# A change to a kernel

A Trainium2 kernel in Tile. Each change is traced through the code before it is run; then its result is given, and at the end why.

## The inputs

From the reference program:

~~~python
D_MODEL = 2048
BATCH = 1
SEQ = 256
DEPTH = 1
PLE_DIM = 256
ATTN_HEADS = 16
ATTN_KV_HEADS = 4
ATTN_HEAD_DIM = 64
ATTN_GROUP = ATTN_HEADS // ATTN_KV_HEADS
ATTN_Q_WIDTH = ATTN_HEADS * ATTN_HEAD_DIM
ATTN_KV_WIDTH = ATTN_KV_HEADS * ATTN_HEAD_DIM
WINDOW = 128
ATTN_BLOCK = 128
ROPE_THETA = 10000.0
HGRN_WIDTH = D_MODEL // 2
HGRN_EXPAND = 128
HGRN_HEADS = HGRN_WIDTH // HGRN_EXPAND
HGRN_DK = HGRN_EXPAND
HGRN_DV = HGRN_WIDTH // HGRN_HEADS
HGRN_CHUNK = 64
D_FF = ((8 * D_MODEL + 3 * 256 - 1) // (3 * 256)) * 256
RMS_EPS = 1e-6
IN_SIZES = (ATTN_Q_WIDTH, ATTN_KV_WIDTH, ATTN_KV_WIDTH,
            HGRN_HEADS * HGRN_DK, HGRN_HEADS * HGRN_DK, HGRN_HEADS * HGRN_DV, HGRN_HEADS * HGRN_DV,
            D_MODEL, D_MODEL)
IN_WIDTH = sum(IN_SIZES)
DEPTH_2 = 2
D_FOURIER = D_MODEL // 2
FOURIER_GROUPS = 8
FOURIER_GROUP_DIM = D_FOURIER // FOURIER_GROUPS
V_HEAD_DIM = 128
D_ATTN = D_MODEL // 2
N_HEADS = D_ATTN // V_HEAD_DIM
QK_NOPE_DIM = 128
def setup_inputs(seed=0):
    out = dict(first_inputs(seed))
    for name, value in second_inputs(seed + 1).items():
        if name != "x":
            out[name + "_2"] = value
    return out
def setup_inputs(seed=0):
    import zlib
    import numpy as np
    out = dict(_drawn_inputs(seed))
    spreads = {}
    factors = {'attn_sinks': 3.077,
     'hgrn_gnorm': 3.795,
     'g_mix_post': 3.887,
     'g_ffn_pre': 3.934,
     'g_ffn_post': 5.387,
     'g_ple_pre': 8.0,
     'g_ple_post': 5.672,
     'b_ada_2': 8.0,
     'q_norm_2': 8.0,
     'w_q_b_2': 4.884,
     'kv_norm_2': 8.0}
    for name, (base, spread) in spreads.items():
        noise = np.random.default_rng([zlib.crc32(name.encode()), seed]).standard_normal(out[name].shape)
        drawn = base * np.exp(spread * noise) if base else spread * noise
        out[name] = __import__('jax').numpy.asarray(drawn.astype(out[name].dtype))
    for name, factor in factors.items():
        out[name] = (out[name] * factor).astype(out[name].dtype)
    return out
~~~

## The kernel

This version passes the check below. Parts that the changes do not touch are left out, as marked.

~~~python
import math
from collections import deque
import concourse.bass as bass
import concourse.tile as tile
from concourse import mybir
F32 = mybir.dt.float32
F32R = mybir.dt.float32r
I32 = mybir.dt.int32
U8 = mybir.dt.uint8
BF16 = mybir.dt.bfloat16
AF = mybir.ActivationFunctionType
ALU = mybir.AluOpType
AX = mybir.AxisListType
P = 128
EPS = 1e-6
D = 2048
D_FF = 5632
NEG = -1e30
LEVELS = (64, 32, 16, 8, 4, 2, 1)
ALPHA = (2 * 2) ** 0.25
RAW = 3
RING = 8
CAPS = (8, 8, 8, 8)
TAILS = (4, 4, 4, 4)
HEADS = (8, 8, 8, 8)
PAGES = 46
TMPS = 9
MS_BANKS = 4
BACK = 0.3
LOOK = 0.2
GRACE = 0.25
STAG = 0.0
BLOCK = 0.1
SLACK = (3.0, 8.0)
ADA_DT = 6.0
class Clock:
    LAT = {"PE": 0.2, "DVE": 0.13, "ACT": 0.17, "POOL": 0.1, "DMA": 2.0}
    def __init__(self):
        self.t = dict.fromkeys(self.LAT, 0.0)
        self.fin = self.dep = 0.0
        self.last = self.first = None
        self.ops = 0
    def begin(self, ready):
        self.fin = self.dep = ready
        self.last = self.first = None
        self.ops = 0
    def op(self, eng, dur):
        s = max(self.t[eng], self.dep if eng == self.last else self.fin)
        self.t[eng] = s + dur
        self.fin = max(self.fin, s + dur + self.LAT[eng])
        self.last = eng
        self.first = self.first or eng
        self.ops += 1
class Eng:
    def __init__(self, clock, eng, name):
        self._c, self._e, self._n = clock, eng, name
    def __getattr__(self, op):
        f = getattr(self._e, op)
        def g(*a, **kw):
            self._c.op(self._n, self.cost(op, a, kw))
            return f(*a, **kw)
        setattr(self, op, g)
        return g
    def cost(self, op, a, kw):
        def size(ap):
            return math.prod(ap.shape[1:])
        if self._n == "PE":
            if op == "transpose":
                return 0.109
            n = size(a[2])
            return max(n, 256) / 2400 if a[2].dtype == F32R else max(4 * n / 2400, 0.03)
        n = size(a[0])
        if self._n == "DVE":
            if op == "reciprocal":
                return 0.07 + n * 8 / 960
            if op in ("tensor_reduce", "bn_stats", "bn_aggr"):
                return 0.07 + size(a[1]) / 960
            if op == "tensor_tensor_scan":
                return 0.07 + n * 2 / 960
            fast = op == "memset" or (op in ("tensor_scalar", "tensor_copy") and a[1].space != bass.MemoryType.PSUM
                                      and a[0].space != bass.MemoryType.PSUM)
            return 0.07 + n / (1920 if fast else 960)
        if self._n == "ACT":
            ptr = sum(kw.get(k) is not None and not isinstance(kw[k], float) for k in ("bias", "scale"))
            return 0.19 + n / 1200 + 0.09 * ptr
        if self._n == "POOL":
            return 0.47
        return n * P * 4 / 360e3
class Timed:
    def __init__(self, nc, clock):
        self.tensor = Eng(clock, nc.tensor, "PE")
        self.vector = Eng(clock, nc.vector, "DVE")
        self.scalar = Eng(clock, nc.scalar, "ACT")
        self.gpsimd = Eng(clock, nc.gpsimd, "POOL")
        self.sync = Eng(clock, nc.sync, "DMA")
class Act:
    def __init__(self, nkt, name):
        n = (nkt + 3) // 4
        self.name = name
        self.hi = [None] * n
        self.lo = [None] * n
        self.ready = {}
class CB:
    def __init__(self, w, c0, n, nk, act, evac, head=0, tail=0, pre=None):
        self.w, self.c0, self.n, self.nk = w, c0, n, nk
        self.act, self.evac, self.head, self.tail, self.pre = act, evac, head, tail, pre
        self.ps = [None, None]
        self.cap = RING
class Task:
    def __init__(self, gen, ready, prio, seq):
        self.gen, self.ready, self.prio, self.seq = gen, ready, prio, seq
    def point(self):
        g = self.gen
        while g.gi_yieldfrom is not None:
            g = g.gi_yieldfrom
        return g.gi_code, g.gi_frame.f_lasti
class Kern:
    def __init__(self, tc, pools, a, out, dbg):
        self.tc = tc
        self.c = Clock()
        self.nc = Timed(tc.nc, self.c)
        self.a, self.out, self.dbg_fn = a, out, dbg
        self.cpool, self.pgp, self.tmp_p, self.smp, self.psp, self.msp, self.dramp = pools
        self.free, self.lanes, self.seq = [], {}, 0
        self.bank = [0.0] * MS_BANKS
        self.tmps = TMPS
        self.chunks, self.raw, self.spl = [], {}, {}
        self.n_load = self.n_copy = self.n_sub = 0
        self.use, self.due = 0.0, []
        self.engine = {}
        self.raw_free = deque([0.0] * RAW)
        self.hl_free = deque()
        self.live, self.cap = 0, RING
        self.mm_free = deque([0.0] * 4)
        self.horizon = 0.0
    def pg(self, name, shape=(P, 1024), dt=F32):
        return self.pgp.tile(list(shape), dt, tag="pg", name=name)
    def can_tmp(self, n=1):
        return self.tmps >= n
    def tmp(self, name, shape=(P, 512), dt=F32):
        assert self.tmps > 0, name
        self.tmps -= 1
        return self.tmp_p.tile(list(shape), dt, tag="tmp", name=name)
    def drop(self, n=1):
        self.tmps += n
    def sm(self, name, n):
        return self.smp.tile([P, n], F32, tag=f"sm{n}", name=name)
    def const(self, name, shape, dt=F32):
        return self.cpool.tile(list(shape), dt, name=name, tag=name)
    def ms_free(self, n=1, tmps=0):
        now = max(self.c.t["PE"], self.horizon)
        return len(self.bank) >= n and sorted(self.bank)[n - 1] <= now and self.tmps >= tmps
    def ms(self, name, shape=(P, 512)):
        self.bank.sort()
        t = self.bank.pop(0)
        self.c.dep = max(self.c.dep, t)
        self.c.fin = max(self.c.fin, t)
        return self.msp.tile(list(shape), F32, tag="ms", name=name)
    def rel(self, n=1):
        self.bank += [self.c.fin] * n
    def dbg(self, name, ap):
        if self.dbg_fn:
            self.dbg_fn(self.tc.nc, name, ap)
    def plan(self, cbs):
        t = 0.0
        for cb in cbs:
            cb.first = len(self.chunks)
            nkc = cb.nk // 2
            hd = min(cb.head, nkc)
            mid = max(hd, nkc - cb.tail)
            cb.seq = [(kc, (h,), h == 1) for h in range(2) for kc in range(hd)]
            cb.seq += [(kc, (0, 1), True) for kc in range(hd, mid)]
            cb.seq += [(kc, (h,), h == 1) for h in range(2) for kc in range(mid, nkc)]
            due = {}
            for kc, hs, _ in cb.seq:
                due.setdefault(kc, t)
                t += len(hs) * 6 * cb.n / 2400
            for kc in range(nkc):
                self.chunks.append((cb, kc))
                self.due.append(due[kc])
    def load_ahead(self):
        while self.n_load < len(self.chunks) and self.raw_free:
            cb, kc = self.chunks[self.n_load]
            t = self.pg("raw", (P, 2, 512))[:, :, :cb.n]
            src = cb.w[kc * 256:(kc + 1) * 256, cb.c0:cb.c0 + cb.n]
            self.c.begin(self.raw_free.popleft())
            self.nc.sync.dma_start(t, src.rearrange("(k p) n -> p k n", p=P))
            self.raw[self.n_load] = t, self.c.fin
            self.n_load += 1
    def copy_ready(self):
        i = self.n_copy
        if i >= self.n_load or self.live >= self.cap:
            return None
        return max(self.raw[i][1], self.hl_free[0] if self.hl_free else 0.0)
    def copy_next(self):
        i = self.n_copy
        n = self.chunks[i][0].n
        self.c.begin(self.copy_ready())
        if self.hl_free:
            self.hl_free.popleft()
        self.live += 1
        wh, wl = [self.pg("wh", (P, 2, 512), F32R)[:, :, :n] for _ in range(2)]
        self.nc.scalar.copy(wh, self.raw[i][0])
        self.spl[i] = [wh, wl, self.c.fin]
        self.n_copy += 1
    def sub_next(self):
        i = self.n_sub
        wh, wl, t = self.spl[i]
        self.c.begin(t)
        self.nc.vector.tensor_tensor(wl, self.raw.pop(i)[0], wh.bitcast(F32), op=ALU.subtract)
        self.raw_free.append(self.c.fin)
        self.spl[i][2] = self.c.fin
        self.n_sub += 1
        self.load_ahead()
    def urgency(self, i):
        slack = self.due[i] - self.use
        return 0.5 if slack < SLACK[0] else 1.7 if slack < SLACK[1] else 2.5
    def spawn(self, gen, lane=None, prio=2, ready=None):
        t = Task(gen, self.c.fin if ready is None else ready, prio, self.seq)
        self.seq += 1
        if lane is None:
            self.free.append(t)
        else:
            self.lanes.setdefault(lane, deque()).append(t)
    def tasks(self):
        return self.free + [q[0] for q in self.lanes.values() if q]
    def advance(self, t):
        self.c.begin(t.ready)
        at = t.point()
        try:
# ... lines 231 to 247 left out
    def side(self, until=None):
        now = (self.c.t["PE"] if until is None else until) + LOOK
        self.horizon = now
        c = self.c
# ... lines 252 to 285 left out
    def wait(self, cond):
        now = self.c.t["PE"]
        n = 0
        while not cond():
            self.side(now)
            now += 0.1
            n += 1
            if n > 20000:
                raise RuntimeError("work is missing")
    def hold(self, cond):
        if not cond():
            c = self.c
            was = c.fin, c.dep, c.last, c.ops
            self.wait(cond)
            c.fin, c.dep, c.last, c.ops = was
    def want_tmp(self, n=1):
        self.hold(lambda: self.tmps >= n)
    def need(self, act, g, h):
        if (g, h) not in act.ready:
            self.wait(lambda: (g, h) in act.ready)
        self.c.t["PE"] = max(self.c.t["PE"], act.ready[g, h])
    def visit(self, cb, kc, halves, last):
# ... lines 308 to 312 left out
        for h in halves:
            if cb.ps[h] is None:
                cb.ps[h] = self.psp.tile([P, 512], F32, tag="mm", name="mm")
# ... lines 316 to 319 left out
            for k in range(2):
# ... lines 321 to 331 left out
                if kt == cb.nk - 1:
# ... lines 333 to 335 left out
                    if cb.tail:
                        self.spawn(e, None, h)
                    else:
                        for _ in e:
# ... lines 340 to 345 left out
    def evac(self, gen):
        if gen is not None:
            yield from gen
        self.mm_free.append(self.c.fin)
    def run_cb(self, cb):
        self.cap = cb.cap
        if cb.pre:
            self.c.begin(self.c.t["PE"])
            cb.pre()
        for kc, hs, last in cb.seq:
            self.visit(cb, kc, hs, last)
    def act_slices(self, act, g, h, n=4):
        if act.hi[g] is None:
            act.hi[g] = self.pg(act.name + "h", (P, 4, 256), F32R)
            act.lo[g] = self.pg(act.name + "l", (P, 4, 256), F32R)
        s = slice(h * P, (h + 1) * P)
        return act.hi[g][:, :n, s], act.lo[g][:, :n, s]
    def transposes(self, pt, src):
        n = src.shape[-1] // P
        for i in range(n):
            self.nc.tensor.transpose(pt[:, i, :], src[:, i * P:(i + 1) * P], self.ident)
# ... lines 367 to 392 left out
    def square(self, acc, src):
        j = self.tmp_p.tile([P, 512], BF16, tag="junk", name="junk", bufs=2)[:, :src.shape[-1]]
        self.nc.scalar.activation(j, src, AF.Square, accum_out=acc)
    def rstd(self, ss, n, width):
        nc = self.nc
        t = self.sm("rs", 2)
        nc.vector.tensor_reduce(t[:, 0:1], ss, axis=AX.X, op=ALU.add)
        nc.vector.tensor_scalar(t[:, 0:1], t[:, 0:1], 1.0 / width, EPS, op0=ALU.mult, op1=ALU.add)
        nc.gpsimd.tensor_tensor(t[:, 1:2], t[:, 0:1], self.mhalf, op=ALU.pow)
        return t[:, 1:2]
    def ln_stats(self, st):
        nc = self.nc
        t = self.sm("ln", 5)
        nc.vector.bn_aggr(t[:, 0:2], st)
        nc.vector.tensor_scalar(t[:, 2:3], t[:, 1:2], EPS, None, op0=ALU.add)
        nc.gpsimd.tensor_tensor(t[:, 3:4], t[:, 2:3], self.mhalf, op=ALU.pow)
        nc.vector.scalar_tensor_tensor(t[:, 4:5], t[:, 0:1], -1.0, t[:, 3:4], op0=ALU.mult, op1=ALU.mult)
        return t[:, 3:4], t[:, 4:5]
    def rope(self, dst, src, cos, sin):
        nc = self.nc
        n = src.shape[1]
        cb = cos[:, None, None, :].to_broadcast([P, n, 2, 32])
        sb = sin[:, None, :].to_broadcast([P, n, 32])
        ta, tb = [self.tmp_p.tile([P, 8, 2, 32], F32, tag="rope", name="ra", bufs=2)[:, :n] for _ in range(2)]
        nc.vector.tensor_tensor(ta, src, cb, op=ALU.mult)
        nc.vector.tensor_tensor(tb[:, :, 0], src[:, :, 1], sb, op=ALU.mult)
        nc.vector.tensor_tensor(tb[:, :, 1], src[:, :, 0], sb, op=ALU.mult)
        nc.vector.tensor_tensor(dst[:, :, 0], ta[:, :, 0], tb[:, :, 0], op=ALU.subtract)
        nc.vector.tensor_tensor(dst[:, :, 1], ta[:, :, 1], tb[:, :, 1], op=ALU.add)
    def bcast(self, dst, row):
        self.nc.sync.dma_start(dst, row.to_broadcast([P, row.shape[-1]]))
    def setup(self, act):
# ... lines 425 to 436 left out
        def vec(name):
            nc.sync.dma_start(rows[self.vr[name], :], a[name].rearrange("l (t p) -> (l t) p", p=P))
        def xload(h):
            for j in range(4):
                nc.sync.dma_start(self.xp[j][:, h, :], a["x"][0, h * P:(h + 1) * P, j * 512:(j + 1) * 512])
# ... lines 442 to 470 left out
        def rest():
# ... lines 472 to 496 left out
            yield from self.setup_rope()
        self.spawn(rest())
    def col(self, name, n=None, off=0):
        s = self.vr[name]
        return self.cols[:, s.start + off:(s.start + off + n) if n else s.stop]
# ... lines 502 to 564 left out
    def gen_x(self, h, act):
        ss = self.const(f"ssx{h}", (P, 4))
        left = [4]
        def more(j, x):
            self.square(ss[:, j:j + 1], x)
            left[0] -= 1
            if not left[0]:
                self.rstd1[h] = self.rstd(ss, 4, D)
        self.feed(act, h, lambda j: self.xp[j][:, h, :], self.col("g_mix_pre"), more, prio=h)
    def feed(self, act, h, get, gain, more=None, prio=0, tmps=0):
# ... lines 575 to 613 left out
        for j in range(4):
            self.spawn(one(j), None, prio + j * BLOCK, t0 + j * STAG)
    def gen_ada(self, l):
        nc = self.nc
# ... lines 618 to 620 left out
        def load(i):
            if i < len(todo):
                t, kt = todo[i]
                buf[i] = self.pg("wada")
                nc.sync.dma_start(buf[i], w[kt * P:(kt + 1) * P, t * 1024:(t + 1) * 1024])
# ... lines 626 to 652 left out
    def evac_aq(self, cbi):
        def f(h, ps):
            if cbi == 0:
                self.aq[h] = self.pg("aq", (P, 1024))
            dst = self.aq[h][:, cbi * 512:(cbi + 1) * 512].rearrange("p (n t i) -> p n t i", t=2, i=32)
            self.rope(dst, ps.rearrange("p (n t i) -> p n t i", t=2, i=32), self.csr[:, 0, h, :], self.csr[:, 1, h, :])
        return f
    def evac_akv(self, h, ps):
        nc = self.nc
        if h == 0:
            self.av = self.pg("av", (P, 2, 512))
        self.want_tmp()
        kd = self.tmp("kd", (P, 4, 2, 2, 32))
        src = ps[:, 0:256].rearrange("p (n t i) -> p n t i", t=2, i=32)
        self.rope(kd[:, :, 0], src, self.csr[:, 0, h, :], self.csr[:, 1, h, :])
        nc.vector.tensor_copy(kd[:, :, 1], kd[:, :, 0])
        nc.scalar.activation(self.av[:, h, 0:256], ps[:, 256:512], AF.Copy, scale=self.rstd1[h])
        self.kd[h] = kd
    def gen_att_qk(self, act):
# ... lines 672 to 692 left out
        for h in range(2):
            self.spawn(self.gen_att(act, h, qT[h], kT), f"att{h}")
    def gen_att(self, act, h, qT, kT):
        nc = self.nc
# ... lines 697 to 699 left out
        for b in range(16 // nh):
# ... lines 701 to 705 left out
            S = self.ms("S", (P, nh, nk * P))
# ... lines 707 to 757 left out
    def evac_copy(self, store, j):
        def f(h, ps):
            if h == 0:
                store[j] = self.pg("tok", (P, 2, 512))
            self.hold(lambda: self.rstd1[h] is not None)
            self.nc.scalar.activation(store[j][:, h, :], ps, AF.Copy, scale=self.rstd1[h])
        return f
    def evac_hg(self, j):
        def f(h, ps):
            if h == 0:
                self.hg[j] = self.pg("hg", (P, 2, 512))
            t = self.hg[j][:, h, :]
            self.nc.scalar.activation(t, ps, AF.Silu, scale=self.rstd1[h])
            tv = t.rearrange("p (n v) -> p n v", v=P)
            self.nc.vector.tensor_tensor(tv, tv, self.gnorm[:, None, :].to_broadcast([P, 4, P]), op=ALU.mult)
        return f
    def gen_hgrn(self, grp, act):
        nc = self.nc
        def hv(t, h):
            return t.rearrange("p (d h) n -> p d h n", h=2)[:, :, h, :]
# ... lines 778 to 823 left out
        S = self.pg("hS", (P, 8, P))
# ... lines 825 to 852 left out
        Sc = self.tmp_p.tile([P, 4, P], F32, tag="Sc", name="Sc", bufs=1)
        nc.scalar.copy(Sc, ps)
        self.rel()
        for li, m in enumerate(LEVELS):
            nn = 64 // m
            def lv(t):
                return t.rearrange("p i (n t m) -> p (i n) t m", t=2, m=m)
            E = self.pg("E", (P, 8, P))
# ... lines 861 to 919 left out
    def evac_sig(self, h, ps):
        self.want_tmp()
        t = self.tmp("sgt")
        self.nc.scalar.activation(t, ps, AF.Sigmoid, scale=self.rstd1[h])
        self.gt[h] = t
    def evac_ab(self, j):
        def f(h, ps):
            if h == 0:
                self.mg[j] = self.pg("mg", (P, 2, 512))
            self.nc.vector.tensor_tensor(self.mg[j][:, h, :], ps, self.gt[h], op=ALU.mult)
            self.drop()
        return f
    def evac_hb(self, j, act):
        def f(h, ps):
            nc = self.nc
            nc.vector.tensor_tensor(self.gt[h], ps, self.gt[h], op=ALU.mult)
            nc.vector.tensor_tensor(self.mg[j][:, h, :], self.mg[j][:, h, :], self.gt[h], op=ALU.add)
            self.drop()
            self.spawn(self.gen_t(act, j, h, self.mg[j][:, h, :]), None, 1.5)
        return f
    def load_row(self, store, row):
        t = [self.pg("row") for _ in range(2)]
        for i in range(2):
            self.bcast(t[i], row[:, i * 1024:(i + 1) * 1024])
        store[:] = [t[j // 2][:, (j % 2) * 512:(j % 2 + 1) * 512] for j in range(4)]
    def residual(self, h, stats, mp, act, gain, store):
# ... lines 946 to 949 left out
        def start():
            r = self.rstd(stats[h], 4, D)
            def get(j):
                x = xp[j][:, h, :]
                nc.vector.scalar_tensor_tensor(x, mp[j][:, h, :], r, x, op0=ALU.mult, op1=ALU.add)
                return x
            def more(j, x):
                self.square(ss[:, j:j + 1], x)
                left[0] -= 1
                if not left[0]:
                    store[h] = self.rstd(ss, 4, D)
            self.feed(act, h, get, gain, more, prio=h)
            yield
        self.spawn(start(), None, h)
    def gen_ln(self, h, st, l, act, x):
        nc = self.nc
# ... lines 966 to 968 left out
        def get(j):
            xh = self.tmp("xh")
            nc.scalar.activation(xh, x[j][:, h, :], AF.Identity, bias=nb, scale=r)
            return xh
# ... lines 973 to 978 left out
    def new_xd(self):
        self.xd = [self.dramp.tile([P, 2, 512], F32, tag="xd", name="xd", bufs=4) for _ in range(4)]
    def gen_x3(self, h, stats, mp, act):
        nc = self.nc
        r = self.rstd(stats[h], 4, D)
        st = self.sm("bst", 24).rearrange("p (a b) -> p a b", b=6)
        for j in range(5):
            if j < 4:
                x = self.xp[j][:, h, :]
                nc.vector.scalar_tensor_tensor(x, mp[j][:, h, :], r, x, op0=ALU.mult, op1=ALU.add)
            if j:
                nc.vector.bn_stats(st[:, j - 1, :], self.xp[j - 1][:, h, :])
        yield from self.gen_ln(h, st, 0, act, self.xp)
    def gen_fprep(self, l):
        nc = self.nc
        wf = self.pg("wf", (P, 8, P))
        nc.sync.dma_start(wf, self.a["w_fmix_2"][l].rearrange("g c d -> c g d"))
        yield
        fab = []
        for i in range(2):
            hi = self.pg("fh", (P, 8, P), F32R)
            lo = self.pg("fl", (P, 8, P), F32R)
            fab.append((hi, lo))
            for q in range(2):
                while not self.ms_free():
                    yield
                ps = self.ms("fp", (P, 4, P))
                nc.tensor.matmul(ps, self.dcs[:, i, :], wf[:, q * 4:q * 4 + 4, :], start=True, stop=True)
                yield
                hs = hi[:, q * 4:q * 4 + 4, :]
                nc.scalar.copy(hs, ps)
                yield
                nc.vector.tensor_tensor(lo[:, q * 4:q * 4 + 4, :], ps, hs.bitcast(F32), op=ALU.subtract)
                self.rel()
        self.fab = fab
    def gen_fcs(self):
        nc = self.nc
        t = self.pg("cst", (P, 2, 512))
        nc.sync.dma_start(t, self.a["dft256"])
        yield
        fcs = self.pg("csh", (P, 2, 512), F32R), self.pg("csl", (P, 2, 512), F32R)
        nc.scalar.copy(fcs[0], t)
        yield
        nc.vector.tensor_tensor(fcs[1], t, fcs[0].bitcast(F32), op=ALU.subtract)
        self.fcs = fcs
    def evac_u(self, j):
        def f(h, ps):
            nc = self.nc
            if h == 0:
                self.u[j] = (self.pg("uh", (P, 2, 512), F32R), self.pg("ul", (P, 2, 512), F32R))
            hi, lo = self.u[j]
            nc.scalar.copy(hi[:, h, :], ps)
            nc.vector.tensor_tensor(lo[:, h, :], ps, hi[:, h, :].bitcast(F32), op=ALU.subtract)
        return f
    def gen_fourier(self, act):
        nc = self.nc
        while self.fcs is None or self.fab is None:
            yield
        csh, csl = self.fcs
        for j in range(2):
            while self.u[j] is None or self.zf[j] is None or self.zf[j][1] < 2:
                yield
            uh, ul = self.u[j]
            for g4 in range(4):
# ... lines 1043 to 1067 left out
                for i in range(2):
                    wh, wl = self.fab[i]
                    for w, t in ((wh, th), (wl, th), (wh, tl)):
                        nc.tensor.matmul(py, w[:, g, :], t[:, i, :], start=(n == 0), stop=(n == 5))
# ... lines 1072 to 1095 left out
    def evac_zf(self, j):
        def f(h, ps):
            if h == 0:
                self.zf[j] = [self.pg("zf", (P, 2, 512)), 0]
            self.nc.scalar.activation(self.zf[j][0][:, h, :], ps, AF.Silu)
            self.zf[j][1] += 1
        return f
    def evac_cq(self, l, act):
        def f(h, ps):
            self.want_tmp()
            t = self.tmp("cq")
            ss = self.sm("ss1", 1)
            self.square(ss, ps)
            self.nc.vector.tensor_copy(t, ps)
            self.rq[h] = self.rstd(ss, 1, 512)
            self.spawn(self.gen_t(act, 0, h, t, self.col("q_norm_2", 4, 4 * l), 1), None, 1.5)
        return f
    def evac_ckv(self, l, act):
        def f(h, ps):
# ... lines 1115 to 1124 left out
            nc.vector.tensor_copy(t[:, 320:384], t[:, 256:320])
            self.spawn(self.gen_ckv(act, h, t, self.col("kv_norm_2", 2, 2 * l)), None, 1.5)
        return f
    def gen_ckv(self, act, h, t, gain):
        while not self.ms_free():
            yield
        pt = self.ms("pt", (P, P))
        self.nc.tensor.transpose(pt, t[:, 256:384], self.ident)
        yield
        if self.krT is None:
            self.krT = self.tmp_p.tile([P, 256], F32, tag="krT", name="krT", bufs=1)
        self.nc.scalar.copy(self.krT[:, h * P:(h + 1) * P], pt)
        self.rel()
        yield from self.gen_t(act, 0, h, t[:, 0:256], gain, 1)
    def evac_qb(self, j):
        def f(h, ps):
            self.want_tmp()
            t = self.tmp("qt", (P, 2, 256))
            self.nc.scalar.activation(t[:, :, 0:192], ps[:, 0:384].rearrange("p (n f) -> p n f", f=192), AF.Copy,
                                      scale=self.rq[h])
            self.spawn(self.gen_q(j, h, t), None, 1.5)
        return f
    def gen_q(self, j, h, t):
# ... lines 1148 to 1151 left out
        r = self.smp.tile([P, 2, 2, 32], F32, tag="qr", name="qr", bufs=3)
# ... lines 1153 to 1168 left out
    def evac_kvb(self, j):
        def f(h, ps):
            nc = self.nc
            if j == 0 and h == 0:
                self.vt = [self.pg("vt") for _ in range(2)]
                self.knT = [self.pg("knT", (P, 4, 256)) for _ in range(2)]
            self.want_tmp()
            kt = self.tmp("kt", (P, 2, P))
            pv = ps.rearrange("p (n t f) -> p n t f", t=2, f=P)
            nc.scalar.activation(kt, pv[:, :, 0, :], AF.Copy, scale=self.rkv[h])
            nc.vector.tensor_scalar(self.vt[h][:, j * 256:(j + 1) * 256].rearrange("p (n f) -> p n f", f=P),
                                    pv[:, :, 1, :], self.rkv[h], None, op0=ALU.mult)
            self.spawn(self.gen_k(j, h, kt), None, 1.5)
        return f
    def gen_k(self, j, h, kt):
# ... lines 1184 to 1195 left out
    def gen_mla(self, act, q4, h):
# ... lines 1197 to 1204 left out
        for p2 in range(2):
            while not self.ms_free(1, 1):
                yield
            S = self.ms("S", (P, 2, 256))
# ... lines 1209 to 1253 left out
            yield
        t = self.oa[q4][:, h, :]
        nc.vector.tensor_tensor(t, t, self.za[q4][0][:, h, :], op=ALU.mult)
        yield
        yield from self.gen_t(act, 2 + q4, h, t)
    def evac_za(self, j):
        def f(h, ps):
            if h == 0:
                self.za[j] = [self.pg("za", (P, 2, 512)), 0]
            self.nc.scalar.activation(self.za[j][0][:, h, :], ps, AF.Silu)
            self.za[j][1] += 1
        return f
    def gen_gate(self, l):
        nc = self.nc
        while self.ada_done[l] < 3:
            yield
        t = [self.pg("grow", (P, 8, P)) for _ in range(2)]
        g = self.modc[l][:, 32:48]
        for j in range(4):
            while not self.ms_free():
                yield
            ps = self.ms("gr", (P, 4, P))
            for i in range(4):
                f = 4 * j + i
                nc.tensor.matmul(ps[:, i, :], g[:, f:f + 1].to_broadcast([P, P]), self.ident, start=True, stop=True)
            yield
            nc.scalar.copy(t[j // 2][:, (j % 2) * 4:(j % 2) * 4 + 4, :], ps)
            self.rel()
        self.gbn = [t[j // 2].rearrange("p a b -> p (a b)")[:, (j % 2) * 512:(j % 2 + 1) * 512] for j in range(4)]
    def evac_out2(self, j, st):
        def f(h, ps):
            nc = self.nc
            self.want_tmp()
            t = self.tmp("gy")
            nc.vector.tensor_tensor(t, ps, self.gb[j], op=ALU.mult)
            x = self.xp[j][:, h, :]
            nc.vector.scalar_tensor_tensor(x, x, ALPHA, t, op0=ALU.mult, op1=ALU.add)
            self.drop()
            yield
            nc.vector.bn_stats(st[h][:, j, :], x)
            if j == 3:
                self.after(h)
        return f
    def gen_deep(self, h, st, l, act):
        nc = self.nc
        r, nb = self.ln_stats(st[h])
        st2 = self.sm("bst", 24).rearrange("p (a b) -> p a b", b=6)
        for j in range(4):
            x = self.xp[j][:, h, :]
            nc.scalar.activation(x, x, AF.Identity, bias=nb, scale=r)
            nc.vector.tensor_tensor(x, x, self.lng[j], op=ALU.mult)
            nc.vector.tensor_tensor(x, x, self.lnb[j], op=ALU.add)
            if act is not None:
                nc.vector.bn_stats(st2[:, j, :], x)
            else:
                nc.sync.dma_start(self.out[0, h * P:(h + 1) * P, j * 512:(j + 1) * 512], x)
            yield
        if act is not None:
            yield from self.gen_ln(h, st2, l + 1, act, self.xp)
    def build(self):
        nc, a = self.nc, self.a
        win, wab, whb = a["w_in"][0], a["w_attn_branch"][0], a["w_hgrn_branch"][0]
        wout, wgu, wdn = a["w_out"][0], a["w_gate_up"][0], a["w_down"][0]
        wpg, wpp = a["w_ple_gate"][0], a["w_ple_proj"][0]
        self.aq = [None, None]
        self.kd = [None, None]
        self.hf, self.hq = [None, None], [None, None]
        self.hi, self.hg = [None, None], [None, None]
        self.gt = [None, None]
        self.mg = [None] * 4
        gb1, gb2, gb3 = [None] * 4, [None] * 4, [None] * 4
        h1, yt, yh, mt = Act(16, "h1"), Act(8, "yt"), Act(8, "yh"), Act(16, "mt")
        h2, h3, pe = Act(16, "h2"), Act(16, "h3"), Act(2, "pe")
        rstd2, rstd3 = [None, None], [None, None]
        prog = []
        def cb(w, j, nk, act, evac, c0=None, n=512, **kw):
            c = CB(w, j * 512 if c0 is None else c0, n, nk, act, evac, **kw)
            prog.append(c)
            return c
        cb(win, 7, 16, h1, self.evac_copy(self.hi, 0), head=8)
        cb(win, 0, 16, h1, self.evac_aq(0))
        cb(win, 1, 16, h1, self.evac_aq(1))
        cb(win, 2, 16, h1, self.evac_akv)
        cb(win, 5, 16, h1, self.evac_copy(self.hf, 0), pre=lambda: self.spawn(self.gen_att_qk(yt)))
        cb(win, 3, 16, h1, self.evac_copy(self.hq, 0))
        cb(win, 9, 16, h1, self.evac_hg(0), pre=lambda: self.spawn(self.gen_hgrn(0, yh), "hg"))
        cb(win, 6, 16, h1, self.evac_copy(self.hf, 1))
        cb(win, 4, 16, h1, self.evac_copy(self.hq, 1), pre=lambda: self.spawn(self.gen_hgrn(1, yh), "hg"))
        cb(win, 8, 16, h1, self.evac_copy(self.hi, 1))
        cb(win, 10, 16, h1, self.evac_hg(1))
        for j in range(4):
            cb(win, 11 + j, 16, h1, self.evac_sig)
            cb(wab, j, 8, yt, self.evac_ab(j))
        for j in range(4):
            cb(win, 15 + j, 16, h1, self.evac_sig)
            cb(whb, j, 8, yh, self.evac_hb(j, mt))
        ss1 = [self.const(f"ssa{h}", (P, 4)) for h in range(2)]
        mp1 = [None] * 4
        def pre_out():
            self.load_row(gb1, a["g_mix_post"])
            self.xp = [self.pg("x", (P, 2, 512)) for _ in range(4)]
            for j in range(4):
                nc.sync.dma_start(self.xp[j], a["x"][0, :, j * 512:(j + 1) * 512].rearrange("(h p) n -> p h n", p=P))
        def ev_out(j):
            def f(h, ps):
                if h == 0:
                    mp1[j] = self.pg("mp", (P, 2, 512))
                self.square(ss1[h][:, j:j + 1], ps)
                yield
                nc.vector.tensor_tensor(mp1[j][:, h, :], ps, gb1[j], op=ALU.mult)
                if j == 3:
                    self.residual(h, ss1, mp1, h2, self.col("g_ffn_pre"), rstd2)
            return f
        for j in range(4):
            cb(wout, j, 16, mt, ev_out(j), tail=4 if j == 3 else 0, pre=pre_out if j == 0 else None)
        part = [None] * 4
        ss2 = [self.const(f"ssb{h}", (P, 4)) for h in range(2)]
        def ev_gate(h, ps):
            self.hold(lambda: rstd2[h] is not None)
            self.want_tmp()
            t = self.tmp("sgt")
            nc.scalar.activation(t, ps, AF.Silu, scale=rstd2[h])
            self.gt[h] = t
        def ev_up(act, g):
            def f(h, ps):
                t = self.gt[h]
                nc.vector.scalar_tensor_tensor(t, ps, rstd2[h], t, op0=ALU.mult, op1=ALU.mult)
                self.spawn(self.gen_t(act, g, h, t, None, 1), None, 1.5)
            return f
        def ev_down(c, j):
            def f(h, ps):
                if c == 0:
                    if h == 0:
                        part[j] = self.pg("part", (P, 2, 512))
                    nc.scalar.copy(part[j][:, h, :], ps)
                    return
                p = part[j][:, h, :]
                nc.vector.tensor_tensor(p, ps, p, op=ALU.add)
                if c == 2:
                    yield
                    self.square(ss2[h][:, j:j + 1], p)
                    yield
                    nc.vector.tensor_tensor(p, p, gb2[j], op=ALU.mult)
                    if j == 3:
                        self.residual(h, ss2, part, h3, self.col("g_ple_pre"), rstd3)
            return f
        b0 = 0
        for c, nb in enumerate((4, 4, 3)):
            ff = Act(4 * nb, f"ff{c}")
            for i in range(nb):
                b = b0 + i
                cb(wgu, b, 16, h2, ev_gate, head=8 if b == 0 else 0)
                cb(wgu, 11 + b, 16, h2, ev_up(ff, i))
            for j in range(4):
                wd = wdn[b0 * 512:(b0 + nb) * 512, :]
                cb(wd, j, 4 * nb, ff, ev_down(c, j), tail=4 if (c == 2 and j == 3) else 0,
                   pre=(lambda: self.load_row(gb2, a["g_ffn_post"])) if (c == 2 and j == 0) else None)
            b0 += nb
        em = [None] * 4
        ss3 = [self.const(f"ssc{h}", (P, 4)) for h in range(2)]
        def gen_p():
            while not self.can_tmp():
                yield
            pp = self.tmp("pp", (P, 2, 256))
            nc.sync.dma_start(pp, a["p"][0, 0].rearrange("(h p) n -> p h n", p=P))
            yield
            for h in range(2):
                yield from self.gen_t(pe, 0, h, pp[:, h, :])
            self.drop()
        def ev_proj(j):
            def f(h, ps):
                if h == 0:
                    em[j] = self.pg("em", (P, 2, 512))
                nc.scalar.copy(em[j][:, h, :], ps)
            return f
        hb = [Act(16, f"hb{l}") for l in range(2)]
        def ev_pg(j):
            def f(h, ps):
                self.hold(lambda: rstd3[h] is not None)
                self.want_tmp()
                t = self.tmp("sgt")
                nc.scalar.activation(t, ps, AF.Sigmoid, scale=rstd3[h])
                yield
                nc.vector.tensor_tensor(em[j][:, h, :], em[j][:, h, :], t, op=ALU.mult)
                self.drop()
                yield
                self.square(ss3[h][:, j:j + 1], em[j][:, h, :])
                yield
                nc.vector.tensor_tensor(em[j][:, h, :], em[j][:, h, :], gb3[j], op=ALU.mult)
                if j == 3:
                    self.spawn(self.gen_x3(h, ss3, em, hb[0]), None, h)
            return f
        for j in range(4):
            cb(wpp, j, 2, pe, ev_proj(j))
        for j in range(4):
            cb(wpg, j, 16, h3, ev_pg(j), head=8 if j == 0 else 0, tail=4 if j == 3 else 0,
               pre=(lambda: self.load_row(gb3, a["g_ple_post"])) if j == 0 else None)
        prog[-10].pre = lambda: self.spawn(gen_p())
        def pre_pg3():
            self.new_xd()
            self.fab = self.gbn = self.fcs = None
            self.spawn(self.gen_fcs(), "misc")
            self.spawn(self.gen_fprep(0), "misc")
            self.spawn(self.gen_gate(0), "misc")
        prog[-2].pre = pre_pg3
        self.lng, self.lnb = [None] * 4, [None] * 4
        for l in range(2):
            w2, wq, wkv, wo = a["w_in_2"][l], a["w_q_b_2"][l], a["w_kv_b_2"][l], a["w_out_2"][l]
            ha, cqa, cka, ya = hb[l], Act(4, "cq"), Act(2, "ck"), Act(16, "yy")
            def pre_l(l=l, ya=ya):
                self.u, self.zf, self.za = [None, None], [None, None], [None, None]
                self.rq, self.rkv = [None, None], [None, None]
                self.qnT = self.krT = None
                self.qready = 0
                self.oa = [None, None]
            def pre_att(ya=ya):
                for h in range(2):
                    for q4 in range(2):
                        self.spawn(self.gen_mla(ya, q4, h))
            def pre_f(ya=ya):
                self.spawn(self.gen_fourier(ya))
            def pre_o(l=l, ya=ya):
                self.wait(lambda: self.gbn is not None)
                self.gb = self.gbn
                self.xp = [self.pg("x", (P, 2, 512)) for _ in range(4)]
                for j in range(4):
                    nc.sync.dma_start(self.xp[j], self.xd[j])
                self.load_row(self.lng, a["ln_g_2"][l:l + 1])
                self.load_row(self.lnb, a["ln_b_2"][l:l + 1])
            for j in range(2):
                cb(w2, j, 16, ha, self.evac_u(j), **(dict(head=8, pre=pre_l) if j == 0 else {}))
            for j in range(2):
                cb(w2, 0, 16, ha, self.evac_zf(j), c0=1024 + j * 512, pre=pre_f if j == 0 else None)
            cb(w2, 0, 16, ha, self.evac_cq(l, cqa), c0=2048)
            cb(w2, 0, 16, ha, self.evac_ckv(l, cka), c0=2560, n=320)
            for j in range(4):
                cb(wq, j, 4, cqa, self.evac_qb(j), c0=j * 384, n=384)
            for j in range(4):
                cb(wkv, j, 2, cka, self.evac_kvb(j))
            for j in range(2):
                cb(w2, 0, 16, ha, self.evac_za(j), c0=2880 + j * 512, pre=pre_att if j == 0 else None)
            st = [self.const(f"bst{l}{h}", (P, 4, 6)) for h in range(2)]
            def after(h, l=l, st=st):
                nxt = hb[l + 1] if l == 0 else None
                self.spawn(self.gen_deep(h, st, l, nxt), None, h)
            def pre_next():
                self.new_xd()
                self.fab = self.gbn = None
                self.spawn(self.gen_fprep(1), "misc")
                self.spawn(self.gen_gate(1), "misc")
            def pre_oj(after=after, pre_o=pre_o):
                self.after = after
                pre_o()
            for j in range(4):
                cb(wo, j, 16, ya, self.evac_out2(j, st), tail=4 if j == 3 else 0,
                   pre=pre_oj if j == 0 else pre_next if (j == 2 and l == 0) else None)
        edges = [n for n, c in enumerate(prog[:-1]) if c.tail]
        for n, cap, tail, head in zip(edges, CAPS, TAILS, HEADS):
            prog[n].cap = prog[n + 1].cap = cap
            prog[n].tail = tail
            while not prog[n + 1].head:
                n += 1
            prog[n + 1].head = head
        self.plan(prog)
        with self.tc.manual_schedule():
            self.setup(h1)
            def ada():
                while not hasattr(self, "cact"):
                    yield
                for l in range(2):
                    yield from self.gen_ada(l)
            self.spawn(ada(), "ada", 3)
            for c in prog:
                self.run_cb(c)
            self.wait(lambda: not self.tasks())
def trn_kernel(tc, a, out, dbg=None):
    with (
        tc.tile_pool(name="const", bufs=1) as cpool,
        tc.tile_pool(name="pages", bufs=PAGES) as pgp,
        tc.tile_pool(name="tmp", bufs=TMPS) as tmp_p,
        tc.tile_pool(name="small", bufs=6) as smp,
        tc.tile_pool(name="mm", bufs=4, space=bass.MemoryType.PSUM) as psp,
        tc.tile_pool(name="ms", bufs=MS_BANKS, space=bass.MemoryType.PSUM) as msp,
        tc.tile_pool(name="dram", bufs=1, space=bass.MemoryType.DRAM) as dramp,
    ):
        Kern(tc, (cpool, pgp, tmp_p, smp, psp, msp, dramp), a, out, dbg).build()
_INS = ['x', 'p', 'positions', 'g_mix_pre', 'w_in', 'attn_sinks', 'hgrn_lb_logits', 'hgrn_gnorm',
        'w_attn_branch', 'w_hgrn_branch', 'w_out', 'g_mix_post', 'g_ffn_pre', 'w_gate_up', 'w_down',
        'g_ffn_post', 'g_ple_pre', 'w_ple_gate', 'w_ple_proj', 'g_ple_post', 'c_2', 'positions_2',
        'w_ada_2', 'b_ada_2', 'w_in_2', 'q_norm_2', 'w_q_b_2', 'kv_norm_2', 'w_kv_b_2', 'w_fmix_2',
        'w_out_2', 'ln_g_2', 'ln_b_2']
def shape_constants():
    import numpy as np
    c = {"ident": np.eye(P, dtype=np.float32)}
    q, k = np.arange(P)[:, None], np.arange(P)[None, :]
    am = np.zeros((P, 256), np.float32)
    am[:, :P] = np.where(k > q, 0.0, NEG)
    am[:, P:] = np.where(k <= q, 0.0, NEG)
    c["amask"] = am
    hm = np.zeros((P, 7, 64), np.int32)
    s = np.arange(P)
    for i, m in enumerate(LEVELS):
        t = np.array([n * 2 * m + m + r for n in range(64 // m) for r in range(m)])
        hm[:, i, :] = (s[:, None] // (2 * m) == t[None, :] // (2 * m)) & (s[:, None] % (2 * m) < m)
    c["hmask"] = hm.reshape(P, 7 * 64)
    c["inv_freq"] = (10000.0 ** (-np.arange(32, dtype=np.float64) / 32)).astype(np.float32)[None, :]
    i = np.arange(P)
    ang = 2 * np.pi * (np.outer(i, i) % P) / P
    nrm = 1.0 / math.sqrt(256 * P)
    c["dft128"] = np.stack([np.cos(ang) * nrm, -np.sin(ang) * nrm], 1).astype(np.float32)
    i = np.arange(256)
    ang = 2 * np.pi * (np.outer(i, i) % 256) / 256
    cs = np.concatenate([np.cos(ang), np.sin(ang)], 1).astype(np.float32)
    c["dft256"] = np.ascontiguousarray(cs.reshape(2, P, 512).transpose(1, 0, 2))
    return c
def kernel(**inputs):
    import numpy as np
    import concourse.bacc as bacc
    from concourse.bass_utils import run_bass_kernel_spmd
    nc = bacc.Bacc("TRN2", target_bir_lowering=False, num_devices=1, dynamic_dma_scratch_size=1024)
    arrays, args = {}, {}
    src = {n: np.ascontiguousarray(inputs[n]) for n in _INS}
    src.update(shape_constants())
    for name, a in src.items():
        arrays[f"in_{name}"] = a
        args[name] = nc.dram_tensor(f"in_{name}", a.shape, mybir.dt.from_np(a.dtype), kind="ExternalInput").ap()
    out = nc.dram_tensor("out_0", (1, 256, D), F32, kind="ExternalOutput").ap()
    with tile.TileContext(nc) as tc:
        trn_kernel(tc, args, out)
    r = run_bass_kernel_spmd(nc, [arrays], core_ids=[0])
    return r.results[0]["out_0"]
~~~

## The check

Each version is built for the chip and then run in the instruction-level simulator with its race detector on. The run must end, and the outputs must be finite and agree with the reference within bounds. A version can fail by a data race, a semaphore race, a deadlock, NaN or inf, wrong values, a read of memory that it has not written, or a refusal by the build. The simulator fills memory that was never written with NaN and refuses most reads of bytes that still belong to an earlier tile. Tile gives a tile its slot at its first write; tiles of one tag take their slots in the order in which the code first writes them, while other ready work may be reordered; a deadlock over slots is found when the kernel is built.

## Change 1, to the kernel above

~~~diff
--- before.py
+++ after.py
@@ -27,7 +27,7 @@
 TMPS = 9
 MS_BANKS = 4
 BACK = 0.3
-LOOK = 0.2
+LOOK = 0.3
 GRACE = 0.25
 STAG = 0.0
 BLOCK = 0.1
@@ -1451,10 +1451,7 @@
         prog[-10].pre = lambda: self.spawn(gen_p())
         def pre_pg3():
             self.new_xd()
-            self.fab = self.gbn = self.fcs = None
-            self.spawn(self.gen_fcs(), "misc")
-            self.spawn(self.gen_fprep(0), "misc")
-            self.spawn(self.gen_gate(0), "misc")
+            self.fcs = None
         prog[-2].pre = pre_pg3
         self.lng, self.lnb = [None] * 4, [None] * 4
         for l in range(2):
@@ -1466,6 +1463,12 @@
                 self.qnT = self.krT = None
                 self.qready = 0
                 self.oa = [None, None]
+                self.fab = self.gbn = None
+            def pre_u1(l=l):
+                if l == 0:
+                    self.spawn(self.gen_fcs(), "misc")
+                self.spawn(self.gen_fprep(l), "misc")
+                self.spawn(self.gen_gate(l), "misc")
             def pre_att(ya=ya):
                 for h in range(2):
                     for q4 in range(2):
@@ -1481,7 +1484,7 @@
                 self.load_row(self.lng, a["ln_g_2"][l:l + 1])
                 self.load_row(self.lnb, a["ln_b_2"][l:l + 1])
             for j in range(2):
-                cb(w2, j, 16, ha, self.evac_u(j), **(dict(head=8, pre=pre_l) if j == 0 else {}))
+                cb(w2, j, 16, ha, self.evac_u(j), **(dict(head=8, pre=pre_l) if j == 0 else dict(pre=pre_u1)))
             for j in range(2):
                 cb(w2, 0, 16, ha, self.evac_zf(j), c0=1024 + j * 512, pre=pre_f if j == 0 else None)
             cb(w2, 0, 16, ha, self.evac_cq(l, cqa), c0=2048)
@@ -1498,9 +1501,6 @@
                 self.spawn(self.gen_deep(h, st, l, nxt), None, h)
             def pre_next():
                 self.new_xd()
-                self.fab = self.gbn = None
-                self.spawn(self.gen_fprep(1), "misc")
-                self.spawn(self.gen_gate(1), "misc")
             def pre_oj(after=after, pre_o=pre_o):
                 self.after = after
                 pre_o()
~~~

### Trace

1. The diff, hunk by hunk.
   - `LOOK = 0.2` becomes `0.3`: it feeds `now` and `self.horizon` in `side`, hence `ms_free`. No buffer, only emission order.
   - `pre_pg3` (pre of `prog[-2]`, third `wpg` block): keeps `new_xd()` and `self.fcs = None`; drops the resets of `fab` and `gbn` and the spawns of `gen_fcs`, `gen_fprep(0)`, `gen_gate(0)`.
   - `pre_l` gains `self.fab = self.gbn = None`; new `pre_u1` spawns those generators in lane "misc" (`gen_fcs` only at l = 0). Tags: pg, ms.
   - The second `evac_u` block of each layer gets `pre=pre_u1`.
   - `pre_next` keeps only `new_xd()`; its reset and the spawns of `gen_fprep(1)`, `gen_gate(1)` go.

2. Python binding. `pre_u1(l=l)` binds l at definition, and `run_cb` calls `cb.pre()` with no argument, so layer 0 gets 0 and layer 1 gets 1. For j = 1 the call is `cb(..., **dict(pre=pre_u1))`, a keyword that CB accepts. The edge loop alters only `cap`, `tail` and `head`, and the pre on `prog[-2]` is set before the loop over layers appends, so it is still the third `wpg` block. Closed.

3. Are `fab`, `gbn` and `fcs` ever read before they are set? The printed reads are `while self.fcs is None or self.fab is None` in `gen_fourier`, `csh, csl = self.fcs` and `self.fab[i]` behind it, and `self.wait(lambda: self.gbn is not None)` in `pre_o`, with `self.gb = self.gbn` behind it. In layer 0 the order is: `pre_pg3` sets fcs to None, `pre_l` (u block 0) sets fab and gbn to None, `pre_u1` spawns the makers, `pre_f` (zf block 0) spawns the reader. Every attribute exists before its first printed read, and the loops poll until it is filled.

4. Does layer 1 take stale values? `pre_l` for l = 1 runs at its first u block and clears fab and gbn; `gen_fprep(1)` then fills fab, assigning `self.fab = fab` only after both i and both q trips. `gen_gate(1)` assigns gbn last. `pre_f` of layer 1 comes after the clear, so `gen_fourier` cannot see layer 0's fab. `fcs` keeps layer 0's pages, and the DFT matrix does not depend on l.

5. Does the layer 1 clear take something from layer 0 that is still in use? Out2 block 3 has a tail, so its evacuations may be emitted after `pre_l(1)`. They read `self.gb[j]`, and `self.gb = self.gbn` in layer 0's `pre_o` saved the list; clearing `self.gbn` drops only the other name. `self.gb` changes next in layer 1's `pre_o`, whose `ya` inputs follow from `hb[1]`, which needs `after(h)` for both h, called at j = 3. For fab: layer 0's `gen_fourier` must fill `ya` before `wo` blocks can be visited (`need`), all before layer 1. Its exact writes are left out, but `wo` has nk = 16 and needs four groups, of which `gen_mla` supplies `2 + q4`, that is 2 and 3. Closed by `need`.

6. Lane "misc" and possible waiting for ever. In layer 0 the lane holds fcs, fprep, gate. The first two wait on no ada result; only `gen_gate` polls `self.ada_done[l] < 3`, and it is last, so fab never sits behind it. In layer 1: fprep(1), gate(1). Could gate(0) still be in front of fprep(1)? Layer 0's `pre_o` waits for gbn, so gate(0) has made its last assignment by then. The ada generator is in its own lane, so it does not queue behind misc. The body of `gen_ada` is left out.

7. Pages, tag "pg", 46 slots. A slot deadlock needs a first write while 46 tiles are held by later-emitted readers. Ring: 3 raw plus 8 pairs wh/wl = 19. The move takes 2 (fcs) + 4 (fab) + 2 (grow), plus transient cst and wf, away from the third `wpg` block and, for layer 1, fab, grow and wf away from out2 block 2; both places get emptier. At the new place, u block 1: `hb` 4 groups × 2 = 8, u 4, ring 19 give 31; fcs 2, fab 4, wf 1, cst 1, grow 2 give 41. Are em 4, xp 4 and gb3 2 still held there? Block u0 visits all 8 kc for both halves, so all of `hb[0]` is ready before u1's pre runs, and the tail work that reads em, gb3 and xp has been emitted, apart from the unseen `xd` stores. 41 is under 46.

8. Later in the layer, is fab now so late that u and zf pile up? One u block is 8 × 2 × 6 × 512 / 2400 = 20.5 µs. fcs is one load of 2 + 1.5 µs, a copy and a subtraction; fprep is one like load and four rounds of matmul, copy and subtract, a few µs each. Together about 20 µs, while zf block 0 ends roughly 41 µs after u1 begins. So `gen_fourier` still finds fab when its zf condition is first met. At cq: hb 8, u 4, fab 4, fcs 2, gbn 2, zf 2, yy 2, cq 2, ring 19 = 45, less whatever fourier has finished; that set matches the old version's at the same point, where fab, fcs and gbn were live as well. The tightness is therefore not increased by the move.

9. Who writes the moved pages before they are read? `wf` is written by `dma_start` before the first `matmul(ps, self.dcs[:, i, :], wf[...])`; fh and fl by `scalar.copy` and the subtraction for q = 0 and 1, covering rows 0 to 7 of 8. `cst` likewise. grow: j = 0..3 fills `t[j // 2]` halves 0 and 4, all 16 rows. `modc[l][:, 32:48]` is guarded by `ada_done[l]`. Whether modc of layer 0 shares storage with a later tile stands in left-out lines; the later `gen_gate(0)` read is the only new exposure.

10. PSUM. Each `ms` tile in fprep and gate is taken after `ms_free()` and given back by `rel()`; at most 4 are live in emission order, equal to `MS_BANKS`. A `start=True` over a whole bank clears its own has_written bits, and the four gate matmuls each write disjoint columns once, so nothing accumulates; the Trainium skill's PSUM page says a first_mm clears bits and not data. Readers on ACT and DVE are ordered by Tile's tracked dependencies.

11. `LOOK = 0.3`. Side work is emitted slightly earlier relative to PE in the model; `tmps >= n`, `len(self.bank) >= n` and `raw_free` remain counted guards, so temporaries and banks cannot be over-subscribed. Could pages, or small tags such as "qr" with bufs=3, hold one tile more? These have no printed count, and `side`, `gen_q` and `gen_hgrn` are partly left out. At FFN chunk 0: h2 8, x 4, part 4, ff 8, ring 19 = 43 plus wada pages, whose number is left out; the tally is close, but those holders are bounded by block structure and not by LOOK.

12. Weighing. No name is read early, no stale list is met, and page demand falls at the two old spawn points and stays at 41 at the new one. The riskiest access is `gen_fourier`'s `self.fab[i]` in layer 1, closed by the clear in `pre_l` ahead of `pre_f` and the poll `self.fab is None`. The remaining doubt is a slot deadlock from the changed interleaving under LOOK, in lines left out. The forecast is that the version will pass.

Verdict before the run: it passes the check (chance of passing: 84 in 100).

### Result

The version passed the check.

## Why change 1 passed

A near version deadlocked:

~~~text
DeadlockException: Deadlock detected!
Tile hb0l_12395 (needed by I-12411, InstTensorTensor from kernel.py::61) is waiting for a slot of tag 'pg' of pool 'pages' (bufs=46); all of that tag's slots are held by acc_11174, csh_11930, csl_11931, em_11395, em_11435, em_11459, em_11480, fh_12014, fh_12042, fl_12015, fl_12043, grow_12165, grow_12166, hb0h_12334, hb0h_12350, hb0h_12375, hb0h_12394, hb0l_12335, hb0l_12351, hb0l_12376, raw_12282, raw_12325, raw_12342, row_11494, wada_12160, wada_12228, wh_12181, wh_12182, wh_12193, wh_12194, wh_12208, wh_12209, wh_12224, wh_12225, wh_12257, wh_12258, wh_12271, wh_12272, wh_12284, wh_12285, w [cut]
[cut]
~~~

From that version to this one:

~~~diff
--- before.py
+++ after.py
@@ -1452,8 +1452,5 @@
         def pre_pg3():
             self.new_xd()
-            self.fab = self.gbn = self.fcs = None
-            self.spawn(self.gen_fcs(), "misc")
-            self.spawn(self.gen_fprep(0), "misc")
-            self.spawn(self.gen_gate(0), "misc")
+            self.fcs = None
         prog[-2].pre = pre_pg3
         self.lng, self.lnb = [None] * 4, [None] * 4
@@ -1467,4 +1464,10 @@
                 self.qready = 0
                 self.oa = [None, None]
+                self.fab = self.gbn = None
+            def pre_u1(l=l):
+                if l == 0:
+                    self.spawn(self.gen_fcs(), "misc")
+                self.spawn(self.gen_fprep(l), "misc")
+                self.spawn(self.gen_gate(l), "misc")
             def pre_att(ya=ya):
                 for h in range(2):
@@ -1482,5 +1485,5 @@
                 self.load_row(self.lnb, a["ln_b_2"][l:l + 1])
             for j in range(2):
-                cb(w2, j, 16, ha, self.evac_u(j), **(dict(head=8, pre=pre_l) if j == 0 else {}))
+                cb(w2, j, 16, ha, self.evac_u(j), **(dict(head=8, pre=pre_l) if j == 0 else dict(pre=pre_u1)))
             for j in range(2):
                 cb(w2, 0, 16, ha, self.evac_zf(j), c0=1024 + j * 512, pre=pre_f if j == 0 else None)
@@ -1499,7 +1502,4 @@
             def pre_next():
                 self.new_xd()
-                self.fab = self.gbn = None
-                self.spawn(self.gen_fprep(1), "misc")
-                self.spawn(self.gen_gate(1), "misc")
             def pre_oj(after=after, pre_o=pre_o):
                 self.after = after
~~~

The place that fails in the near version is the edge from the last `wpg` blocks into layer 0, where the `hb0` pages are first written while `em`, a `row` and the weight ring still hold slots of tag `pg` (46).

The near version spawned `gen_fcs`, `gen_fprep(0)` and `gen_gate(0)` in `pre_pg3`. Its message shows their pages among the holders: `csh`, `csl`, two `fh`, two `fl` and two `grow`, 8 in all. `hb0l_12395`, the last of the eight `hb0` pages, finds no slot. The `fh`, `fl` and `csh` pages have their last reader in `gen_fourier`, behind the u blocks, which need `hb0`; the ring's weights likely wait for `hb0` too. Hence the cycle, together with the order that `manual_schedule` fixes on each engine, which likely keeps the last readers of `em` and the `row` behind the waiting `hb0l` write. The list is cut; 40 holders are legible.

Here the spawns stand in `pre_u1`, pre of the second u block. `run_cb` calls it after the first u block's visits, whose matmuls use every `hb0` group, so all eight `hb0` pages have been claimed before those 8 are. At the old point, 46 holders less 8 leave 38, and `hb0l` makes 39.

The deciding rule comes from the message: a first write waits for a free slot of its tag. The original with `LOOK = 0.2` passes with the early spawns, so the emission order set by LOOK likely leaves it just enough room.

On a chip. No chip run of this version is shown, and a pass in the simulator leaves that open.

The trace in hindsight. Step 7 decided it: "all of `hb[0]` is ready before u1's pre runs". Its total "41" leaves out the ada pages; the message shows two `wada`, and one `acc` whose owner is not printed, beside the ring, so with them live the sum is 44, still under 46. Whether they are live at u1 is not shown. Step 8's "45" leaves them out too; with all three it would be 48, less what `gen_fourier` has finished, so that tally alone closes nothing.
Step 11's question about pages was answered only for FFN chunk 0; the near version, which keeps the early spawns under this LOOK, shows the page margin failing at the layer 0 edge.
Step 12 names `self.fab[i]` as the riskiest access; the tight one is the `hb0l` first write.
The result settles the doubts of steps 8, 9 and 11 for this build and inputs. Steps 5, 6, 9 and 11 leaned partly on left-out lines.

To carry over. When spawns of generators that hold pool pages are moved, or a look-ahead constant changes emission order, list every holder of that tag at the spawn point and at the later first writes, background loads included, and check that the pages which later blocks need first are already claimed or still find a free slot.
